# A change to a kernel

A Trainium2 kernel in raw Bass. Each change is traced through the code before it is run; then its result is given, and at the end why.

## The inputs

From the reference program:

~~~python
D_MODEL = 1024
BATCH = 1
SEQ = 512
DEPTH = 2
PLE_DIM = 256
MLA_HEADS = 8
MLA_NOPE = 64
MLA_ROPE = 32
MLA_V = 64
MLA_QK = MLA_NOPE + MLA_ROPE
MLA_Q_LORA = 384
MLA_KV_LORA = 128
ROPE_THETA = 10000.0
Q_BLOCK = 128
FNET_GROUPS = 4
GQA_Q_HEADS = 8
GQA_KV_HEADS = 2
GQA_GROUP = GQA_Q_HEADS // GQA_KV_HEADS
GQA_HEAD_DIM = 64
WINDOW = 128
WIN_BLOCK = 128
FFN_DIM = -(-8 * D_MODEL // (3 * 256)) * 256
RMS_EPS = 1e-6
IN_SPLITS = (MLA_Q_LORA, MLA_KV_LORA, MLA_ROPE,
             GQA_Q_HEADS * GQA_HEAD_DIM, GQA_KV_HEADS * GQA_HEAD_DIM, GQA_KV_HEADS * GQA_HEAD_DIM,
             D_MODEL, D_MODEL, D_MODEL)
IN_COLS = sum(IN_SPLITS)
DEPTH_2 = 1
CHUNK = 64
N_MEM = 256
BRANCH_WIDTH = 512
N_BRANCH = 3
LRU_WIDTH = BRANCH_WIDTH
LRU_BLOCKS = 8
LRU_BLOCK = LRU_WIDTH // LRU_BLOCKS
CONV_WIDTH = 4
LRU_C = 8.0
POOL_WIDTH = BRANCH_WIDTH
POOL_WINDOWS = (2, 4, 8, 16)
POOL_GROUPS = len(POOL_WINDOWS)
POOL_GROUP = POOL_WIDTH // POOL_GROUPS
ATT_HEADS = 8
def setup_inputs(seed=0):
    out = dict(first_inputs(seed))
    for name, value in second_inputs(seed + 1).items():
        if name != "x":
            out[name + "_2"] = value
    return out
def setup_inputs(seed=0):
    import zlib
    import numpy as np
    out = dict(_drawn_inputs(seed))
    spreads = {}
    factors = {'mla_q_norm': 3.863,
     'gqa_sink': 5.128,
     'g_mix_pre_2': 5.053,
     'lru_b_a_2': 8.0,
     'lru_b_x_2': 8.0,
     'pool_scale_2': 8.0,
     'b_gate_2': 8.0,
     'g_mix_post_2': 7.368,
     'g_mem_pre_2': 8.0,
     'g_mem_kv_2': 5.414,
     'g_mem_post_2': 28.584,
     'g_ffn_pre_2': 21.753,
     'g_ffn_post_2': 37.976}
    for name, (base, spread) in spreads.items():
        noise = np.random.default_rng([zlib.crc32(name.encode()), seed]).standard_normal(out[name].shape)
        drawn = base * np.exp(spread * noise) if base else spread * noise
        out[name] = __import__('jax').numpy.asarray(drawn.astype(out[name].dtype))
    for name, factor in factors.items():
        out[name] = (out[name] * factor).astype(out[name].dtype)
    return out
~~~

## The kernel

This version passes the check below. Parts that the changes do not touch are left out, as marked.

~~~python
from contextlib import ExitStack
import numpy as np
import concourse.bass as bass
from concourse import mybir
F32 = mybir.dt.float32
F32R = mybir.dt.float32r
I32 = mybir.dt.int32
ALU = mybir.AluOpType
ACT = mybir.ActivationFunctionType
AX_X = mybir.AxisListType.X
P = 128
S = 512
D = 1024
DEPTH = 2
KD = D // P
# ... lines 16 to 19 left out
MLA_QK = NOPE + ROPE
Q_LORA, KV_LORA = 384, 128
GROUPS = 4
GW = D // GROUPS
GH = GW // 2
UW = GW + 32
EVEN = S // 2 + 1
EPAD = EVEN + 1
ODD = S // 2
COS_AT = [0] + [S + EPAD * t for t in range(ST - 1)]
HEADS, KV_HEADS, HD = 8, 2, 64
FFN = 2816
KF = FFN // P
# ... lines 33 to 36 left out
BLK = 16
UC = BLK * P
# ... lines 39 to 49 left out
        at = m * (first + second)
# ... lines 51 to 59 left out
TILES = {
# ... lines 61 to 69 left out
    "gu": pair_tiles(8, 8, KF),
    "dn": down_tiles(),
# ... lines 72 to 85 left out
HALF = S // 2
def cols(half):
    return slice(half * HALF, half * HALF + HALF)
# ... lines 89 to 105 left out
    out, parts = [], 0
# ... lines 107 to 118 left out
def stage(name, A=0, **more):
# ... lines 120 to 152 left out
    at, out = dict.fromkeys(KINDS, 0), {}
# ... lines 154 to 158 left out
BASE1, TOTAL1 = bases(STAGES1)
# ... lines 160 to 172 left out
for _name, _w in (("ident", P), ("ones", P), ("window", 3 * P), ("freq", 1), ("phase", 1), ("head", 64),
                  ("mix_post", 8), ("mem_pre", 8), ("mem_kv", 8), ("mem_post", 8), ("ffn_pre", 8),
                  ("ffn_post", 8), ("conv_w", 16), ("conv_b", 4), ("b_a", 4), ("b_x", 4), ("a_param", 4),
                  ("pool", 4), ("per_slope", 4), ("b_gate", 24)):
    CST[_name] = _n
    _n += _w
# ... lines 179 to 184 stand in the diff
    def at(self, kind, stage_name, n):
        return self.layer * TOTAL1[kind] + (self.base[stage_name][kind] + n + AHEAD.get(kind, 0))
    def begun(self, kind, n):
        return self.layer * TOTAL1[kind] + n
    def raw(self, u):
        return (self.layer * (TOTAL1["U"] // 2) + (u // 2 + 1)) * 16
def block_kernel(nc, stream, xT, pT, memT, vec1, gains, cst, pos, out):
    with ExitStack() as ctx:
        def sem(name):
            return ctx.enter_context(nc.semaphore(name))
        def sb(name, kb, shape, dt=F32):
            return nc.alloc_sbuf_tensor_at(name, [P] + shape, dt, offset=MAP_AT + int(kb * KB))
        raw = [sb(f"raw{i}", 8 * i, [UC]) for i in range(2)]
        w_hi = [sb(f"w_hi{i}", 16 + 8 * i, [UC], F32R) for i in range(2)]
        w_lo = [sb(f"w_lo{i}", 32 + 8 * i, [UC], F32R) for i in range(2)]
        x = sb("x", 48, [KD, S])
        h_hi = sb("h_hi", 64, [KD, S], F32R)
        h_lo = sb("h_lo", 80, [KD, S], F32R)
        y = sb("y", 64, [KD, S])
        res = sb("res", 96, [4, S])
        sg = sb("sg", 104, [2, S])
        sq = sb("sq", 108, [2, S])
        rstd = sb("rstd", 112, [2, S])
# ... lines 208 to 220 left out
        def ar(name, kb, shape, dt=F32):
            return sb(name, AR + kb, shape, dt)
# ... lines 223 to 257 left out
        oa_lo = [ar(f"oa_lo{i}", 66 + 4 * i, [S], F32R) for i in range(4)]
        oc_hi = ar("oc_hi", 80, [4, S], F32R)
# ... lines 260 to 272 stand in the diff
        prob_gqa = prob1 + [ar("prob_gqa3", 24, [S])]
        rope_t = [sb("rope_t0", 104, [S]), sb("rope_t1", 106, [S])]
# ... lines 275 to 341 left out
        bank = [ctx.enter_context(nc.psum_tensor(f"bank{i}", [P, S], F32)) for i in range(8)]
# ... lines 343 to 346 left out
        SCORES, TURNED, VALUES = bank[4:6], bank[6], bank[7]
        ident = cst_sb[:, CST["ident"]:CST["ident"] + P]
        ones = cst_sb[:, CST["ones"]:CST["ones"] + P]
        def cc(name, j=0, lo=0, hi=P):
            return cst_sb[lo:hi, CST[name] + j:CST[name] + j + 1]
        def vv(name, j=0):
            return vec[:, VEC1[name] + j:VEC1[name] + j + 1]
        raw_ready = [sem("raw_ready0"), sem("raw_ready1")]
        hi_ready = sem("hi_ready")
        lo_ready = sem("lo_ready")
        tile_done = sem("tile_done")
        part_done = sem("part_done")
        act_took = sem("act_took")
        tile_free = sem("tile_free")
# ... lines 361 to 372 left out
        gated = sem("gated")
        res_ready = sem("res_ready")
        res_hi = sem("res_hi")
        res_split = sem("res_split")
# ... lines 377 to 409 left out
        vw_turned = sem("vw_turned")
        idx_done = sem("idx_done")
# ... lines 412 to 418 stand in the diff
        PP_WITH = [(0, 1), (2, 3), (4,), (5,), (6,), (7,), (), ()]
        Q_SLOTS, MLA_STEPS, NEAR_STEPS = 7, 36, 6
# ... lines 421 to 436 left out
        ATT = {
# ... lines 438 to 465 left out
        NORMS = {
# ... lines 467 to 476 left out
        MERGED = {1: (merged1, m_hi1, m_lo1), 2: (merged2, m_hi2, m_lo2)}
# ... lines 478 to 491 left out
        def _(pe):
            def mac(ps, w, bb, ncol, xh, xl, start, stop, swap=False):
                return mac_at(ps, w_hi[w][:, bb * P:bb * P + ncol], w_lo[w][:, bb * P:bb * P + ncol], xh, xl, start, stop, swap)
# ... lines 495 to 505 left out
                    pe.wait_ge(tile_free, c.at("T", st, n - 3))
# ... lines 507 to 564 left out
            def down(c, a_need):
                st = "dn"
                u0 = c.base[st]["U"]
                for u in range(12):
                    pair, part = u // 3, u % 3
                    pe.wait_ge(lo_ready, c.at("U", st, u + 1))
                    ks = range(8 * part, min(8 * part + 8, KF))
                    for q in range(2):
                        n = 2 * pair + q
                        ps = free_bank(c, st, n) if part == 0 else bank[(c.base[st]["T"] + n) % 4]
# ... lines 575 to 582 stand in the diff
                            mm.then_inc(part_done, 1)
                project_sum(c, "dn", act_took, "A")
            def square_sum(ready, value, src, start, stop, ps=None):
                pe.wait_ge(ready, value)
                ps = SS_BANK if ps is None else ps
                nc.tensor.matmul(ps[:, 0:src.shape[-1]], ones, src, start=start, stop=stop).then_inc(ss_done, 1)
# ... lines 589 to 591 left out
            def direct_sum(c, st, half):
                pe.wait_ge(sq_added, c.at("AD", st, 3))
                pe.wait_ge(act_took, c.at("A", st, 6 + 2 * half))
                parts = [sq_acc[:, cols(half)]] + [sq[:, j, cols(half)] for j in range(2)] + [res[:, half, cols(j)] for j in range(2)]
# ... lines 596 to 624 left out
            def begin(c, st, turn):
                u0 = c.base[st]["U"]
                if turn == 0:
                    pe.wait_ge(lo_ready, c.at("U", st, 1))
                    hi, lo = home(c, u0)
                    two = [free_bank(c, st, n) for n in range(2)]
# ... lines 631 to 772 left out
            def last_units(c, st, hi, lo, sums_at):
                u0, seen = c.base[st]["U"], TILES[st][3][-1] // BLK
# ... lines 775 to 791 left out
            def first_units(c, st, norm_st, before):
                u0 = c.base[st]["U"]
                for half in range(2):
                    at = cols(half)
                    for p in range(2):
# ... lines 797 to 799 left out
                        hi, lo = home(c, u0 + p)
# ... lines 801 to 811 left out
                        mm.then_inc(tile_done, 1)
            def gate_up(c, before):
# ... lines 814 to 828 stand in the diff
                pe.wait_ge(lo_ready, c.at("U", "four1", 1))
                u = c.base["four1"]["U"] % 2
                for n in range(16):
                    g, t = n // ST, n % ST
                    ps = free_bank(c, "four1", n)
                    for j in range(2):
                        k = 2 * g + j
                        if t == 0:
                            pe.wait_ge(res_split, c.at("R", "norm1", k + 1))
# ... lines 838 to 841 left out
                def even_sum(ps, uh, ul, stop):
                    for t in range(ST):
                        w, n = u2 % 2, S if t == 0 else EPAD
                        wh, wl = w_hi[w][:, COS_AT[t]:COS_AT[t] + n], w_lo[w][:, COS_AT[t]:COS_AT[t] + EPAD]
# ... lines 846 to 850 left out
                    pe.wait_ge(tile_free, c.at("T", "four1", 4 * g + 4))
# ... lines 852 to 865 left out
                pe.wait_ge(tile_free, c.at("T", "four1", 16))
# ... lines 867 to 889 left out
                            pe.wait_ge(tile_free, c.at("T", "four2", g + 2))
# ... lines 891 to 903 left out
                pe.wait_ge(tile_free, c.at("T", "uq", 16))
# ... lines 905 to 937 left out
                        pe.wait_ge(tile_free, c.at("T", "z2", 9))
# ... lines 939 to 995 left out
        def unit_steps(st, evac, split, first=0):
# ... lines 997 to 1011 left out
        def _(act):
# ... lines 1013 to 1024 left out
                    act.wait_ge(tile_done if kind == "T" else part_done, c.at(kind, st, n))
# ... lines 1026 to 1034 left out
            def stage_loop(c, st, evac, first=0):
                unit_steps(st, evac, lambda u: split_unit(c, st, u), first)
            def take_hi(c, st, n, a, dst, func=ACT.Copy, src=None, **kw):
                act.wait_ge(tile_done, c.at("T", st, n + 1))
# ... lines 1039 to 1042 left out
                act.wait_ge(tile_done, c.at("T", st, n + 1))
                nc.scalar.activation(dst, bank[(c.base[st]["T"] + n) % 4][:, 0:width], ACT.Copy).then_inc(tile_free, 1)
# ... lines 1045 to 1107 left out
                act.wait_ge(tile_done, c.at("T", st, n + 1))
# ... lines 1109 to 1150 left out
                        act.wait_ge(tile_free, c.at("T", st, n - 2))
# ... lines 1152 to 1155 left out
                            act.wait_ge(tile_free, c.at("T", st, n - 1))
                        act.wait_ge(tile_done, c.at("T", st, n + 1))
# ... lines 1158 to 1165 left out
            def attention(c, st, sink=False, also=None):
# ... lines 1167 to 1173 left out
                for t in range(len(items) + LAG):
# ... lines 1175 to 1186 left out
                    if t < len(items):
# ... lines 1188 to 1193 left out
                        src = a["prob"][t % 4] if a["biased"] else SCORES[t % 2]
# ... lines 1195 to 1215 left out
            def output_hi(c, st, i):
                a = ATT[st]
                act.wait_ge(head_done, c.at("H", st, (i + 1) * (ST if a["per_tile"] == 2 else 1)))
                nc.scalar.activation(a["o"](i)[0], VALUES[:, :], ACT.Copy).then_inc(o_hi_ready, 1)
            def gate_up(c):
                st = "gu"
                u0 = c.base[st]["U"]
                act.preload_act_table(ACT.Silu)
# ... lines 1224 to 1242 stand in the diff
            def load_next_gains(row):
                act.dma_start(g_in[:, :], gains[bass.ds(row, 1)].rearrange("a p n -> (a p) n")).then_inc(gain_loaded, 16)
# ... lines 1245 to 1247 left out
            act.wait_ge(raw_ready[0], 16)
            nc.scalar.activation(w_hi[0][:, :], raw[0][:, :], ACT.Copy).then_inc(hi_ready, 1)
# ... lines 1250 to 1254 left out
            act.wait_ge(raw_ready[1], 16)
            nc.scalar.activation(second[0][:, :], raw[1][:, :], ACT.Copy).then_inc(hi_ready, 1)
            log_table()
            act.wait_ge(tile_done, Counts(BASE1, 0).at("T", "z1a", 2))
# ... lines 1259 to 1269 left out
                    act.wait_ge(tile_done, c.at("T", "four1", n + 1))
# ... lines 1271 to 1287 left out
                        act.wait_ge(tile_done, c.at("T", "four2", n + 1))
# ... lines 1289 to 1302 left out
                        act.wait_ge(tile_done, c.at("T", "z1", 2))
# ... lines 1304 to 1333 left out
                        act.wait_ge(tile_free, c.at("T", "am", n - 2))
# ... lines 1335 to 1343 left out
                act.wait_ge(tile_free, c.at("T", "pp", 0))
                for m in range(KD):
                    for n in PP_WITH[m]:
                        act.wait_ge(tile_done, c.at("T", "pp", n + 1))
# ... lines 1348 to 1352 left out
                    act.wait_ge(tile_free, c.at("T", "ple", n - 1))
# ... lines 1354 to 1362 left out
                        act.wait_ge(tile_free, c.at("T", "ple", n + 1))
# ... lines 1364 to 1442 left out
                        act.wait_ge(tile_free, c.at("T", "lru", 4))
                    act.wait_ge(tile_done, c.at("T", "lru", n + 1))
# ... lines 1445 to 1464 left out
                    act.wait_ge(tile_done, c.at("T", "bm2", 16))
# ... lines 1466 to 1506 left out
        def _(dve):
# ... lines 1508 to 1531 left out
            def low_part(s):
                nc.vector.tensor_tensor(w_lo[s][:, :], raw[s][:, :], w_hi[s][:, :].bitcast(F32), ALU.subtract).then_inc(lo_ready, 1)
            def stage_loop(c, st, evac, first=0):
                unit_steps(st, evac, lambda u: split_unit(c, st, u), first)
            def ps_of(c, st, n):
                return bank[(c.base[st]["T"] + n) % 4]
# ... lines 1538 to 1540 left out
            def copy_out(c, st, n, a, dst, src, wait_act=True):
                if wait_act:
                    dve.wait_ge(act_took, c.at("A", st, a + 1))
                else:
                    dve.wait_ge(tile_done, c.at("T", st, n + 1))
                nc.vector.tensor_copy(dst, src(ps_of(c, st, n))).then_inc(tile_free, 1)
            def scale_out(c, st, n, dst, factor):
                dve.wait_ge(tile_done, c.at("T", st, n + 1))
                nc.vector.tensor_scalar(dst, ps_of(c, st, n)[:, :], factor, None, ALU.mult).then_inc(tile_free, 1)
            def pass_on(c, st, n):
                dve.wait_ge(tile_free, c.at("T", st, n))
# ... lines 1552 to 1579 left out
                        dve.wait_ge(tile_done, c.at("T", st, n + 1))
# ... lines 1581 to 1586 left out
            def post(c, before, st, which, gain, src, also=None, lo=None, lo_now=KD):
                g = vv if which == 1 else cc
                dve.wait_ge(rms_ready, c.at("N", st, 1))
                for m in range(KD + 2):
                    if m < KD:
                        if m >= 2:
                            dve.wait_ge(x_ready, c.at("X", st, m - 1))
                        nc.vector.scalar_tensor_tensor(out=sg[:, m % 2, :], in0=src[:, m, :], scalar=g(gain, m),
                                                       in1=POST_RSTD[:, :], op0=ALU.mult, op1=ALU.mult).then_inc(post_ready, 1)
                    if m == SPLIT_AT.get(before):
                        split_unit(c, before, SPLIT_LATER[before])
                    if also is not None:
                        also(m)
                    if lo is not None and 0 <= m - 2 < lo_now:
                        lo(m - 2)
                if lo is not None:
                    for m in range(lo_now, KD):
                        lo(m)
            def post_shared(c, before, st, which, gain, src):
                g = vv if which == 1 else cc
                dve.wait_ge(rms_ready, c.at("N", st, 1))
                for m in range(KD):
                    i = m // 2
                    if m % 2 == 0 and i >= 1:
                        dve.wait_ge(x_ready, c.at("X", st, i))
                    elif i >= 1:
                        dve.wait_ge(x_summed, c.at("XV", st, i))
                    ins = nc.vector.scalar_tensor_tensor(out=sg[:, m % 2, :], in0=src[:, m, :], scalar=g(gain, m),
                                                         in1=POST_RSTD[:, :], op0=ALU.mult, op1=ALU.mult)
                    if m % 2 == 0:
                        ins.then_inc(post_ready, 1)
                    else:
                        link(ins)
                        nc.vector.tensor_tensor(x[:, m, :], x[:, m, :], sg[:, m % 2, :], ALU.add).then_inc(x_summed, 1)
                split_unit(c, before, SPLIT_LATER[before])
# ... lines 1622 to 1675 left out
                    dve.wait_ge(tile_done, c.at("T", st, n + 1))
# ... lines 1677 to 1688 left out
                        dve.wait_ge(tile_free, c.at("T", st, n + 1))
# ... lines 1690 to 1706 left out
            def split_piece(c, st, u, piece):
# ... lines 1708 to 1710 left out
                ins = nc.vector.tensor_tensor(w_lo[v % 2][:, at], raw[v % 2][:, at], w_hi[v % 2][:, at].bitcast(F32), ALU.subtract)
                if piece == 1:
                    ins.then_inc(lo_ready, 1)
            def attention(c, st, bias=None, sink=False, also=None):
# ... lines 1715 to 1717 left out
                for t in range(len(items) + 2):
                    if t < len(items):
# ... lines 1720 to 1722 left out
                        src = SCORES[t % 2]
                        if a["biased"]:
                            if t >= 4:
                                dve.wait_ge(turned, c.at("I", st, t - 3))
                            src = a["prob"][t % 4]
                            tile, factor = bias(h, b)
# ... lines 1729 to 1757 left out
            def output_lo(c, st, i):
                hi, lo = ATT[st]["o"](i)
                dve.wait_ge(o_hi_ready, c.at("O", st, i + 1))
# ... lines 1761 to 1767 stand in the diff
                        ps = ps_of(c, st, 2 * half + p)
# ... lines 1769 to 1797 stand in the diff
                link(nc.vector.tensor_tensor(dst, rope_t[0][64:96, :], rope_t[1][64:96, :], ALU.add))
            def first_low(v, hi, lo):
                dve.wait_ge(hi_ready, v + 1)
                nc.vector.tensor_tensor(lo[:, :], raw[v][:, :], hi[:, :].bitcast(F32), ALU.subtract).then_inc(lo_ready, 1)
            first_low(0, w_hi[0], w_lo[0])
            for m in range(KD):
                dve.wait_ge(raw_hi, 2 * m + 2)
                nc.vector.scalar_tensor_tensor(out=raw_x_lo[:, m, :], in0=x[:, m, :], scalar=g_in[:, m:m + 1],
                                               in1=raw_x_hi[:, m, :].bitcast(F32), op0=ALU.mult, op1=ALU.subtract).then_inc(raw_split, 2)
# ... lines 1807 to 1809 left out
            nc.vector.tensor_tensor(sq_x[:, 0:2, :], sq_x[:, 0:2, :], sq_x[:, 2:4, :], ALU.add).then_inc(x_halved, 2)
# ... lines 1811 to 1813 left out
            def first_block(L):
# ... lines 1815 to 1853 left out
                        dve.wait_ge(tile_done, c.at("T", "z1", 1))
# ... lines 1855 to 1879 left out
                dve.wait_ge(tile_free, c.at("T", "uq", 16))
# ... lines 1881 to 1903 left out
                def add_am(n):
                    if n % 2 == 1:
                        m = n // 2
                        r = rstd[:, m % 2, :]
                        dve.wait_ge(act_took, c.at("A", "am", m + 1))
                        dve.wait_ge(tile_done, c.at("T", "am", n + 1))
                        nc.vector.scalar_tensor_tensor(out=r, in0=sg[:, m % 2, :], scalar=1.0, in1=ps_of(c, "am", n)[:, :],
                                                       op0=ALU.add, op1=ALU.mult).then_inc(tile_free, 2)
                        dve.wait_ge(tile_free, c.at("T", "am", n + 1))
# ... lines 1913 to 1918 left out
                project(c, "dn")
                def x_lo(m):
                    dve.wait_ge(raw_hi, c.at("W", "xple", m + 1))
# ... lines 1922 to 1928 stand in the diff
                    dve.wait_ge(tile_free, c.at("T", "ple", n))
                    if n < 4:
                        part, by = e[:, n, :], sg[:, n % 2, :]
                    else:
                        half = (n - 4) // 2
                        two = in_turn(half)[n % 2]
# ... lines 1935 to 1974 left out
                dve.wait_ge(tile_free, c.at("T", "z2", 4 - j // 2))
# ... lines 1976 to 2030 left out
                            dve.wait_ge(tile_free, c.at("T", "z2", 14))
# ... lines 2032 to 2063 left out
                dve.wait_ge(tile_free, c.at("T", "lru", 12))
# ... lines 2065 to 2102 left out
            for half in range(2):
                dve.wait_ge(rms_ready, c.at("N", "normh", half + 1))
                for p in range(2):
                    dve.wait_ge(tile_done, c.at("T", "mq", 2 * half + p + 1))
                    for g in range(2):
                        ins = nc.vector.scalar_tensor_tensor(out=mq[:, 2 * p + g, cols(half)], in0=ps_of(c, "mq", 2 * half + p)[:, cols(g)],
                                                             scalar=-ATT["mem"]["scale"], in1=rstd[:, 0, cols(half)],
                                                             op0=ALU.mult, op1=ALU.mult)
                    ins.then_inc(tile_free, 1)
                if half == 0:
                    for u in range(2):
                        split_unit(c, "mq", u)
            attention(c, "mem")
# ... lines 2116 to 2122 stand in the diff
                pool.wait_ge(res_hi, c.at("R", st, m + 1))
                nc.gpsimd.tensor_tensor(dst, src, hi.bitcast(F32), ALU.subtract).then_inc(res_split, 1)
            def norm_begun(c):
                for m in range(KD):
                    split_lo(c, "norm1", m, h_lo[:, m, :], res[:, (c.base["norm1"]["R"] + m) % 4, :], h_hi[:, m, :])
            def norm(c, st, which):
                _, _, hi, lo, width = NORMS[which][st]
                for m in range(KD):
                    r = c.base[st]["R"] + m
                    split_lo(c, st, m, lo[:, m, :], res[:, r % 4, 0:width], hi[:, m, :])
            def merged_lo(c, which):
                _, hi, lo = MERGED[which]
                for m in range(KD):
# ... lines 2136 to 2147 stand in the diff
                    if j >= 2:
                        pool.wait_ge(sq_added, c.at("AD", st, j - 1))
                    nc.gpsimd.tensor_tensor(sq_acc, sq[:, 0, :] if j == 1 else sq_acc, sq[:, j % 2, :], ALU.add).then_inc(sq_added, 1)
            def half_squares(c, st, half, ready=act_took, kind="A"):
                for j in range(2):
                    pool.wait_ge(ready, c.at(kind, st, 5 + 2 * half))
                    pool.wait_ge(sq_added, c.at("AD", st, 3 + j + 2 * half))
                    nc.gpsimd.tensor_tensor(sq_acc[:, cols(half)], sq_acc[:, cols(half)], sq[:, j, cols(half)], ALU.add).then_inc(sq_added, 1)
# ... lines 2156 to 2194 left out
                    pool.wait_ge(tile_free, c.at("T", "uq", 9 + pair))
                else:
                    pool.wait_ge(tile_free, c.at("T", "uq", 9 + pair))
# ... lines 2198 to 2210 left out
                pool.wait_ge(tile_free, c.at("T", st, tiles))
                split_near(kdup_hi[kv][:, :], kdup_lo[:, kv, :], kdup[:, kv, :])
            def split_near_queries(c, pair, st, tiles):
                pool.wait_ge(tile_free, c.at("T", st, tiles))
# ... lines 2215 to 2220 left out
                        pool.wait_ge(tile_free, c.at("T", "uq", h + 1))
# ... lines 2222 to 2257 left out
            pool.wait_ge(tile_done, c.at("T", "z2", 4))
# ... lines 2259 to 2276 left out
    at = [0]
# ... lines 2278 to 2283 left out
    def cut(w, k, lo, n=P):
        return w[k * P:(k + 1) * P, lo:lo + n]
    def column(w, lo, k=KD):
# ... lines 2287 to 2319 left out
        two = np.zeros((P, 2 * UC), f32)
# ... lines 2321 to 2338 left out
        first, rest = np.arange(GH), np.concatenate([[GH], np.arange(GW - 1, GH, -1)])
# ... lines 2340 to 2436 left out
    half = ROPE // 2
# ... lines 2438 to 2473 left out
~~~

## The check

Each version is built for the chip and then run in the instruction-level simulator with its race detector on. The run must end, and the outputs must be finite and agree with the reference within bounds. A version can fail by a data race, a semaphore race, a deadlock, NaN or inf, wrong values, a read of memory that it has not written, or a refusal by the build. The simulator fills memory that was never written with NaN and refuses most reads of bytes that still belong to an earlier tile.

## Change 1, to the kernel above

~~~diff
--- before.py
+++ after.py
@@ -179,6 +179,15 @@
 NCST = _n
 KB = 1024
 MAP_AT = 2304
+PLAIN = 4
+SEVENS = KF - PLAIN
+A_NOW = 8
+PRODUCTS = 7
+P_GATE, P_GATE2, P_ALL, P_UP, P_COLUMN, P_MORE, P_UP2 = range(PRODUCTS)
+PIECES = {P_GATE: 0, P_ALL: 1, P_UP: 2, P_COLUMN: 3}
+PIECE_NEEDED = {P_ALL: 1, P_COLUMN: 2, P_MORE: 3, P_UP2: 4}
+OPERANDS = [P_GATE, P_GATE2, P_MORE, P_UP, P_COLUMN, P_ALL, P_UP2]
+SUMS = {P_UP: 1, P_ALL: 2, P_COLUMN: 3, P_MORE: 4}
 class Counts:
     def __init__(self, base, layer):
         self.base, self.layer = base, layer
@@ -260,13 +269,22 @@
         oc_lo = ar("oc_lo", 0, [4, S], F32R)
         m_hi1 = ar("m_hi1", 24, [KD, S], F32R)
         m_lo1 = ar("m_lo1", 40, [KD, S], F32R)
-        a_hi = ar("a_hi", 0, [KF, S], F32R)
-        a_lo = ar("a_lo", 44, [KF, S], F32R)
+        a_hi0 = ar("a_hi0", 0, [A_NOW, S], F32R)
+        a_lo0 = ar("a_lo0", 16, [A_NOW, S], F32R)
+        a_val = sb("a_val", 64, [KF - A_NOW, S])
+        a_hi1 = ar("a_hi1", 60, [KF - A_NOW, S], F32R)
+        a_lo1 = sb("a_lo1", 64, [KF - A_NOW, S], F32R)
+        half_val = ar("half_val", 32, [PRODUCTS, KD // 2, HALF])
+        half_lo = ar("half_lo", 32, [PRODUCTS, KD // 2, HALF], F32R)
+        half_hi = ar("half_hi", 60, [PRODUCTS, KD // 2, HALF], F32R)
+        late_first = ar("late_first", 84, [KD // 2, HALF])
+        parts = sb("parts", 108, [4, HALF])
+        y_down = ar("y_down", 32, [KD, S])
         e = ar("e", 0, [KD, S])
         sq8 = ar("sq8", 66, [KD, S])
         p_f = ar("p_f", 89.5, [2, S])
-        p_hi = sb("p_hi", 88, [2, S], F32R)
-        p_lo = sb("p_lo", 92, [2, S], F32R)
+        p_hi = ar("p_hi", 48, [2, S], F32R)
+        p_lo = ar("p_lo", 52, [2, S], F32R)
         pT1 = sb("pT1", 96, [ST, S])
         prob1 = [sb("prob1_0", 108, [S]), sb("prob1_1", 110, [S]), ar("prob1_2", 46, [S])]
         prob_mla = prob1 + [sb("prob_mla3", 112, [S])]
@@ -412,7 +430,34 @@
         idx_relu = sem("idx_relu")
         idx_added = sem("idx_added")
         out_done = sem("out_done")
+        half_ready = sem("half_ready")
+        half_rounded = sem("half_rounded")
+        half_split = sem("half_split")
+        sum_ready = sem("sum_ready")
+        factor_hi = sem("factor_hi")
+        factor_ready = sem("factor_ready")
+        product_done = sem("product_done")
+        piece_taken = sem("piece_taken")
+        gate_ready = sem("gate_ready")
+        up_ready = sem("up_ready")
         block = ctx.enter_context(nc.Block())
+        def sevens(c, v, n, per):
+            return (c.layer * SEVENS + v - PLAIN) * per + n
+        def factor(c, v, i, of):
+            w = of[(c.base["gu"]["U"] + i // 4) % 2]
+            return w[:, i % 4 * 4 * P:(i % 4 + 1) * 4 * P]
+        def raw_quarter(c, v, i):
+            return raw[(c.base["gu"]["U"] + v) % 2][:, i * 4 * P:(i + 1) * 4 * P]
+        def factor_value(c, v, i):
+            if i in (P_GATE, P_GATE2, P_UP2):
+                return raw_quarter(c, v, {P_GATE: 0, P_GATE2: 1, P_UP2: 3}[i])
+            return {P_UP: res[:, 2, :], P_ALL: res[:, 3, :], P_COLUMN: raw_quarter(c, v, 2), P_MORE: rstd[:, 1, :]}[i]
+        def chain_banks(v):
+            return bank[4 + 2 * (v % 2)], bank[5 + 2 * (v % 2)]
+        def a_parts(k):
+            if k < A_NOW:
+                return a_hi0[:, k, :], a_lo0[:, k, :]
+            return a_hi1[:, k - A_NOW, :], a_lo1[:, k - A_NOW, :]
         def slope(h):
             return 2.0 ** (-8.0 * (h + 1) / HEADS)
         VC_AT = 18
@@ -575,8 +620,8 @@
                         for k in ks:
                             if u == 0 and q == 0 or k >= 16 and u == 2 and q == 0 or k >= 8 and u == 1 and q == 0:
                                 pe.wait_ge(res_split, a_need(k))
-                            mm = mac(ps[:, :], (u0 + u) % 2, 8 * q + k % 8, P, a_hi[:, k, :], a_lo[:, k, :],
-                                     k == 0, k == KF - 1)
+                            ah, al = a_parts(k)
+                            mm = mac(ps[:, :], (u0 + u) % 2, 8 * q + k % 8, P, ah, al, k == 0, k == KF - 1)
                         if part == 2:
                             mm.then_inc(tile_done, 1)
                         elif q == 1:
@@ -814,15 +859,42 @@
                 st = "gu"
                 u0, t0 = c.base[st]["U"], c.base[st]["T"]
                 first_units(c, st, "norm2", before)
-                with pe.Fori(1, KF // 2) as i:
-                    for p in range(2):
-                        pe.wait_ge(lo_ready, c.at("U", st, p + 1) + i * 2)
-                        for g in range(2):
-                            pe.wait_ge(tile_free, c.at("T", st, 2 * p + g - 3) + i * 4)
-                            for k in range(KD):
-                                mm = mac(bank[(t0 + 2 * p + g) % 4][:, :], (u0 + p) % 2, 8 * g + k, P,
-                                         h_hi[:, k, :], h_lo[:, k, :], k == 0, k == KD - 1)
-                            mm.then_inc(tile_done, 1)
+                for v in range(2, PLAIN):
+                    pe.wait_ge(lo_ready, c.at("U", st, v + 1))
+                    for g in range(2):
+                        pe.wait_ge(tile_free, c.at("T", st, 2 * v + g - 3))
+                        for k in range(KD):
+                            mm = mac(bank[(t0 + 2 * v + g) % 4][:, :], (u0 + v) % 2, 8 * g + k, P,
+                                     h_hi[:, k, :], h_lo[:, k, :], k == 0, k == KD - 1)
+                        mm.then_inc(tile_done, 1)
+                pe.wait_ge(half_split, PRODUCTS * (c.layer + 1))
+                for v in range(PLAIN, KF):
+                    seven_products(c, v)
+            def seven_products(c, v):
+                st = "gu"
+                one, other = chain_banks(v)
+                into = {P_GATE2: other[:, HALF:S], P_UP: other[:, 0:HALF], P_MORE: other[:, 0:HALF]}
+                if v >= PLAIN + 2:
+                    pe.wait_ge(tile_free, c.at("T", st, 2 * (v - 2) + 2))
+                for i in range(PRODUCTS):
+                    if i == P_UP2:
+                        pe.wait_ge(lo_ready, c.at("U", st, v + 1))
+                    else:
+                        pe.wait_ge(factor_ready, sevens(c, v, i + 1, 6))
+                    if i in PIECE_NEEDED:
+                        pe.wait_ge(piece_taken, sevens(c, v, PIECE_NEEDED[i], 4))
+                    ps = into.get(i, one[:, 0:HALF])
+                    wh, wl = factor(c, v, i, w_hi), factor(c, v, i, w_lo)
+                    for k in range(KD // 2):
+                        b = slice(k * P, k * P + P)
+                        opens, on = k == 0 and i in (P_GATE, P_GATE2, P_UP), i not in (P_GATE, P_GATE2, P_UP)
+                        nc.tensor.matmul(ps, wh[:, b], half_hi[:, i, k, :], start=opens, stop=False, skip_group_check=on)
+                        nc.tensor.matmul(ps, wh[:, b], half_lo[:, i, k, :], start=False, stop=False, skip_group_check=on)
+                        mm = nc.tensor.matmul(ps, wl[:, b], half_hi[:, i, k, :], start=False, stop=k == KD // 2 - 1, skip_group_check=on)
+                    if i == P_UP2:
+                        mm.then_inc(tile_done, 2)
+                    else:
+                        mm.then_inc(product_done, 1)
             def first_block(L):
                 c = Counts(BASE1, L)
                 begin(c, "z1a", L)
@@ -1224,19 +1296,63 @@
                 act.wait_ge(tile_free, c.at("T", st, 4))
                 for p in range(2):
                     nc.scalar.activation(sg[:, p, :], sg[:, p, :], ACT.Silu).then_inc(act_took, 1)
-                for p in range(2):
-                    act.wait_ge(gated, c.at("G", st, p + 1))
-                    nc.scalar.activation(a_hi[:, p, :], res[:, p, :], ACT.Copy).then_inc(res_hi, 1)
-                with act.Fori(1, KF // 2) as i:
-                    for p in range(2):
-                        act.wait_ge(tile_free, c.at("T", st, 2 * p + 1) + i * 4)
-                        nc.scalar.activation(sg[:, p, :], sg[:, p, :], ACT.Silu).then_inc(act_took, 1)
-                        act.wait_ge(gated, c.at("G", st, p + 1) + i * 2)
-                        nc.scalar.activation(a_hi[:, bass.ds(i * 2 + p, 1), :].rearrange("p a s -> p (a s)"), res[:, p, :], ACT.Copy).then_inc(res_hi, 1)
-                        act.wait_ge(tile_done, c.at("T", st, 2 * p + 2) + i * 4)
-                        v = (u0 + p) % 2
-                        act.wait_ge(raw_ready[v], c.raw(u0 + p + 2) + i * 16)
-                        nc.scalar.activation(w_hi[v][:, :], raw[v][:, :], ACT.Copy).then_inc(hi_ready, 1)
+                def gated_hi(v):
+                    act.wait_ge(gated, c.at("G", st, v + 1))
+                    src = res[:, v % 2, :] if v < A_NOW else a_val[:, v - A_NOW, :]
+                    nc.scalar.activation(a_parts(v)[0], src, ACT.Copy).then_inc(res_hi, 1)
+                def round_factor(v, i):
+                    if i in SUMS:
+                        act.wait_ge(sum_ready, sevens(c, v, SUMS[i], 4))
+                    else:
+                        act.wait_ge(raw_ready[(u0 + v) % 2], c.raw(u0 + v))
+                    ins = nc.scalar.activation(factor(c, v, i, w_hi), factor_value(c, v, i), ACT.Copy)
+                    ins.then_inc(hi_ready if i == P_UP2 else factor_hi, 1)
+                def down_unit(u):
+                    v = u0 + KF + u
+                    act.wait_ge(raw_ready[v % 2], c.raw(v))
+                    nc.scalar.activation(w_hi[v % 2][:, :], raw[v % 2][:, :], ACT.Copy).then_inc(hi_ready, 1)
+                def silu(v):
+                    nc.scalar.activation(sg[:, v % 2, :], sg[:, v % 2, :], ACT.Silu).then_inc(act_took, 1)
+                gated_hi(0)
+                gated_hi(1)
+                for n, i in enumerate(OPERANDS):
+                    act.wait_ge(half_ready, PRODUCTS * c.layer + n + 1)
+                    nc.scalar.activation(half_hi[:, i, :, :], half_val[:, i, :, :], ACT.Copy).then_inc(half_rounded, 1)
+                for v in range(2, PLAIN):
+                    act.wait_ge(tile_free, c.at("T", st, 2 * v + 1))
+                    silu(v)
+                    gated_hi(v)
+                    act.wait_ge(tile_done, c.at("T", st, 2 * v + 2))
+                    if v >= PLAIN - 2:
+                        for i in (range(4), range(4, PRODUCTS))[v - (PLAIN - 2)]:
+                            round_factor(PLAIN, i)
+                for v in range(PLAIN, KF):
+                    for i in range(PRODUCTS):
+                        if i == P_UP2:
+                            act.wait_ge(tile_done, c.at("T", st, 2 * v + 2))
+                        else:
+                            act.wait_ge(product_done, sevens(c, v, i + 1, 6))
+                        if i in PIECES:
+                            if v > PLAIN and i == P_GATE:
+                                act.wait_ge(gate_ready, sevens(c, v, 0, 1))
+                            if v > PLAIN and i == P_UP:
+                                act.wait_ge(up_ready, sevens(c, v, 0, 1))
+                            if v > PLAIN and i == P_COLUMN:
+                                act.wait_ge(gated, c.at("G", st, v))
+                            ps = chain_banks(v)[1 if i == P_UP else 0]
+                            nc.scalar.activation(parts[:, PIECES[i], :], ps[:, 0:HALF], ACT.Copy).then_inc(piece_taken, 1)
+                        if v + 1 < KF:
+                            round_factor(v + 1, i)
+                        elif i == P_UP:
+                            down_unit(0)
+                        if i == P_ALL and PLAIN <= v - 1 < A_NOW:
+                            gated_hi(v - 1)
+                        if i == P_MORE:
+                            act.wait_ge(gate_ready, sevens(c, v, 1, 1))
+                            silu(v)
+                down_unit(1)
+                for v in range(A_NOW, KF):
+                    gated_hi(v)
             def project(c, st):
                 log_table()
                 stage_loop(c, st, lambda n: squares_of_psum(c, st, n))
@@ -1761,7 +1877,56 @@
                 nc.vector.tensor_tensor(lo, VALUES[:, :], hi.bitcast(F32), ALU.subtract).then_inc(o_split, 1)
             def gate_up(c):
                 st = "gu"
-                t0, u0 = c.base[st]["T"], c.base[st]["U"]
+                u0 = c.base[st]["U"]
+                def normed_half(dst, first, half):
+                    g = (vv if c.base is BASE1 else cc)
+                    for k in range(KD // 2):
+                        ins = nc.vector.scalar_tensor_tensor(out=dst[:, k, :], in0=x[:, first + k, cols(half)], scalar=g("ffn_pre", first + k),
+                                                             in1=rstd[:, 0, cols(half)], op0=ALU.mult, op1=ALU.mult)
+                    return ins
+                def flat(i):
+                    return half_val[:, i, :, :]
+                def mix_halves():
+                    n = PRODUCTS * c.layer
+                    dve.wait_ge(half_ready, n + 3)
+                    nc.vector.tensor_tensor(flat(P_UP), flat(P_GATE), late_first[:, :, :], ALU.subtract).then_inc(half_ready, 1)
+                    nc.vector.tensor_tensor(flat(P_COLUMN), flat(P_MORE), late_first[:, :, :], ALU.subtract).then_inc(half_ready, 1)
+                    dve.wait_ge(half_ready, n + 4)
+                    nc.vector.scalar_tensor_tensor(out=flat(P_ALL), in0=flat(P_UP), scalar=-1.0, in1=flat(P_MORE),
+                                                   op0=ALU.mult, op1=ALU.subtract).then_inc(half_ready, 1)
+                    dve.wait_ge(half_ready, n + 6)
+                    nc.vector.scalar_tensor_tensor(out=flat(P_UP2), in0=flat(P_ALL), scalar=-1.0, in1=flat(P_GATE2),
+                                                   op0=ALU.mult, op1=ALU.subtract).then_inc(half_ready, 1)
+                def half_low(n):
+                    i = OPERANDS[n]
+                    dve.wait_ge(half_rounded, PRODUCTS * c.layer + n + 1)
+                    nc.vector.tensor_tensor(half_lo[:, i, :, :], flat(i), half_hi[:, i, :, :].bitcast(F32), ALU.subtract).then_inc(half_split, 1)
+                def factor_low(v, i):
+                    if i == P_UP2:
+                        dve.wait_ge(hi_ready, c.at("U", st, v + 1))
+                    else:
+                        dve.wait_ge(factor_hi, sevens(c, v, i + 1, 6))
+                    ins = nc.vector.tensor_tensor(factor(c, v, i, w_lo), factor_value(c, v, i), factor(c, v, i, w_hi).bitcast(F32), ALU.subtract)
+                    ins.then_inc(lo_ready if i == P_UP2 else factor_ready, 1)
+                def gate_half(v, i):
+                    dve.wait_ge(product_done, sevens(c, v, i + 1, 6))
+                    dve.wait_ge(piece_taken, sevens(c, v, 1 if i == P_GATE2 else 2, 4))
+                    other = chain_banks(v)[1]
+                    if i == P_GATE2:
+                        nc.vector.tensor_tensor(sg[:, v % 2, 0:HALF], other[:, HALF:S], parts[:, PIECES[P_GATE], :], ALU.add)
+                    else:
+                        nc.vector.tensor_tensor(sg[:, v % 2, HALF:S], other[:, 0:HALF], parts[:, PIECES[P_ALL], :], ALU.add).then_inc(gate_ready, 1)
+                def multiply(v):
+                    dve.wait_ge(act_took, c.at("A", st, v + 1))
+                    dve.wait_ge(tile_done, c.at("T", st, 2 * v + 2))
+                    if v < A_NOW:
+                        dve.wait_ge(res_split, c.at("R", st, v - 1))
+                    dst = res[:, v % 2, :] if v < A_NOW else a_val[:, v - A_NOW, :]
+                    nc.vector.scalar_tensor_tensor(out=dst[:, 0:HALF], in0=chain_banks(v)[0][:, 0:HALF], scalar=-1.0,
+                                                   in1=sg[:, v % 2, 0:HALF], op0=ALU.mult, op1=ALU.mult).then_inc(tile_free, 2)
+                    dve.wait_ge(up_ready, sevens(c, v, 1, 1))
+                    nc.vector.scalar_tensor_tensor(out=dst[:, HALF:S], in0=parts[:, PIECES[P_COLUMN], :], scalar=-1.0,
+                                                   in1=sg[:, v % 2, HALF:S], op0=ALU.mult, op1=ALU.mult).then_inc(gated, 1)
                 for half in range(2):
                     dve.wait_ge(rms_ready, c.at("N", "norm2", half + 1))
                     for p in range(2):
@@ -1769,29 +1934,55 @@
                         dve.wait_ge(tile_done, c.at("T", st, 2 * half + p + 1))
                         nc.vector.tensor_tensor(sg[:, p, cols(half)], ps[:, cols(0)], rstd[:, 0, cols(half)], ALU.mult)
                         nc.vector.tensor_tensor(res[:, p, cols(half)], ps[:, cols(1)], rstd[:, 0, cols(half)], ALU.mult).then_inc(tile_free, 1)
+                        if half == 1 and p == 0:
+                            normed_half(late_first[:, :, :], 0, 1)
+                            normed_half(half_val[:, P_MORE, :, :], KD // 2, 1).then_inc(half_ready, 1)
                     if half == 0:
                         split_unit(c, st, 0)
+                        normed_half(half_val[:, P_GATE, :, :], 0, 0).then_inc(half_ready, 1)
+                        normed_half(half_val[:, P_GATE2, :, :], KD // 2, 0).then_inc(half_ready, 1)
                 dve.wait_ge(tile_free, c.at("T", st, 4))
                 for p in range(2):
                     dve.wait_ge(act_took, c.at("A", st, p + 1))
                     nc.vector.tensor_tensor(res[:, p, :], res[:, p, :], sg[:, p, :], ALU.mult).then_inc(gated, 1)
                 dve.wait_ge(gated, c.at("G", st, 2))
                 split_unit(c, st, 1)
-                with dve.Fori(1, KF // 2) as i:
-                    for p in range(2):
-                        dve.wait_ge(tile_done, c.at("T", st, 2 * p + 1) + i * 4)
-                        dve.wait_ge(lo_ready, c.at("U", st, p + 1) + i * 2)
-                        nc.vector.tensor_tensor(sg[:, p, :], bank[(t0 + 2 * p) % 4][:, :], rstd[:, 0, :], ALU.mult).then_inc(tile_free, 1)
-                        dve.wait_ge(tile_done, c.at("T", st, 2 * p + 2) + i * 4)
-                        dve.wait_ge(res_split, c.at("R", st, p - 1) + i * 2)
-                        nc.vector.tensor_tensor(res[:, p, :], bank[(t0 + 2 * p + 1) % 4][:, :], rstd[:, 0, :], ALU.mult).then_inc(tile_free, 1)
-                        dve.wait_ge(tile_free, c.at("T", st, 2 * p + 2) + i * 4)
-                        dve.wait_ge(act_took, c.at("A", st, p + 1) + i * 2)
-                        nc.vector.tensor_tensor(res[:, p, :], res[:, p, :], sg[:, p, :], ALU.mult).then_inc(gated, 1)
-                        dve.wait_ge(hi_ready, c.at("U", st, p + 3) + i * 2)
-                        low_part((u0 + p) % 2)
+                mix_halves()
+                for v in range(2, PLAIN):
+                    ps = [ps_of(c, st, 2 * v + g) for g in range(2)]
+                    dve.wait_ge(tile_done, c.at("T", st, 2 * v + 1))
+                    nc.vector.tensor_tensor(sg[:, v % 2, :], ps[0][:, :], rstd[:, 0, :], ALU.mult).then_inc(tile_free, 1)
+                    if v == 2:
+                        for n in range(4):
+                            half_low(n)
+                    dve.wait_ge(tile_done, c.at("T", st, 2 * v + 2))
+                    dve.wait_ge(res_split, c.at("R", st, v - 1))
+                    nc.vector.tensor_tensor(res[:, v % 2, :], ps[1][:, :], rstd[:, 0, :], ALU.mult).then_inc(tile_free, 1)
+                    dve.wait_ge(tile_free, c.at("T", st, 2 * v + 2))
+                    dve.wait_ge(act_took, c.at("A", st, v + 1))
+                    nc.vector.tensor_tensor(res[:, v % 2, :], res[:, v % 2, :], sg[:, v % 2, :], ALU.mult).then_inc(gated, 1)
+                    if v < PLAIN - 2:
+                        dve.wait_ge(hi_ready, c.at("U", st, v + 3))
+                        low_part((u0 + v) % 2)
+                    else:
+                        for i in (range(4), range(4, PRODUCTS))[v - (PLAIN - 2)]:
+                            factor_low(PLAIN, i)
+                for v in range(PLAIN, KF):
+                    for i in range(PRODUCTS):
+                        if i == P_GATE and v > PLAIN:
+                            multiply(v - 1)
+                        if i in (P_GATE2, P_MORE):
+                            gate_half(v, i)
+                        if v + 1 < KF:
+                            factor_low(v + 1, i)
+                        elif i == P_UP:
+                            dve.wait_ge(hi_ready, c.at("U", st, KF + 1))
+                            low_part((u0 + KF) % 2)
+                multiply(KF - 1)
+                dve.wait_ge(hi_ready, c.at("U", st, KF + 2))
+                low_part((u0 + KF + 1) % 2)
             def project(c, st):
-                stage_loop(c, st, lambda n: copy_out(c, st, n, n, y[:, n, :], lambda ps: ps[:, :]))
+                stage_loop(c, st, lambda n: copy_out(c, st, n, n, y_down[:, n, :], lambda ps: ps[:, :]))
             def rotate(ps, dst, last):
                 link(nc.vector.tensor_tensor(rope_t[0][64:96, :], ps[64:96, :], cs[64:96, :], ALU.mult))
                 link(nc.vector.tensor_tensor(rope_t[1][64:96, :], ps[96:P, :], cs[96:P, :], ALU.mult))
@@ -1922,7 +2113,7 @@
                     if m == 4:
                         dve.wait_ge(tile_done, c.at("T", "pp", 8))
                     nc.vector.tensor_tensor(h_lo[:, m, :], x[:, m, :], h_hi[:, m, :].bitcast(F32), ALU.subtract).then_inc(raw_split, 1)
-                post(c, "dn", "post2", 1, "ffn_post", y, lo=x_lo)
+                post(c, "dn", "post2", 1, "ffn_post", y_down, lo=x_lo)
                 split_unit(c, "pp", 0)
                 def gate_ple(n):
                     dve.wait_ge(act_took, c.at("A", "ple", n + 1))
@@ -2116,7 +2307,7 @@
             project_norm(c, "mo", "postm", 2, "mem_post", "norm2")
             gate_up(c)
             project(c, "dn")
-            post_shared(c, "dn", "post2", 2, "ffn_post", y)
+            post_shared(c, "dn", "post2", 2, "ffn_post", y_down)
         @block.gpsimd
         def _(pool):
             def split_lo(c, st, m, dst, src, hi):
@@ -2136,12 +2327,54 @@
                     r = c.base["cm"]["R"] + m
                     split_lo(c, "cm", m, lo[:, m, :], res[:, r % 4, :], hi[:, m, :])
             def gate_up(c):
-                with pool.Fori(0, KF // 2) as i:
-                    for p in range(2):
-                        pool.wait_ge(res_hi, c.at("R", "gu", p + 1) + i * 2)
-                        nc.gpsimd.tensor_tensor(a_lo[:, bass.ds(i * 2 + p, 1), :].rearrange("p a s -> p (a s)"), res[:, p, :],
-                                                a_hi[:, bass.ds(i * 2 + p, 1), :].rearrange("p a s -> p (a s)").bitcast(F32),
-                                                ALU.subtract).then_inc(res_split, 1)
+                st = "gu"
+                u0 = c.base[st]["U"]
+                def gated_lo(v):
+                    pool.wait_ge(res_hi, c.at("R", st, v + 1))
+                    src = res[:, v % 2, :] if v < A_NOW else a_val[:, v - A_NOW, :]
+                    hi, lo = a_parts(v)
+                    nc.gpsimd.tensor_tensor(lo, src, hi.bitcast(F32), ALU.subtract).then_inc(res_split, 1)
+                def half_low(n):
+                    i = OPERANDS[n]
+                    pool.wait_ge(half_ready, PRODUCTS * (c.layer + 1))
+                    pool.wait_ge(half_rounded, PRODUCTS * c.layer + n + 1)
+                    nc.gpsimd.tensor_tensor(half_lo[:, i, :, :], half_val[:, i, :, :], half_hi[:, i, :, :].bitcast(F32),
+                                            ALU.subtract).then_inc(half_split, 1)
+                def weight_sum(v, i):
+                    gate, gate2, up, up2 = [raw_quarter(c, v, n) for n in range(4)]
+                    one, two = {P_UP: (up, up2), P_ALL: (factor_value(c, v, P_UP), gate), P_COLUMN: (gate, up),
+                                P_MORE: (factor_value(c, v, P_ALL), gate2)}[i]
+                    pool.wait_ge(raw_ready[(u0 + v) % 2], c.raw(u0 + v))
+                    if v > PLAIN and i != P_COLUMN:
+                        pool.wait_ge(factor_ready, sevens(c, v - 1, i + 1, 6))
+                    if SUMS[i] > 1:
+                        pool.wait_ge(sum_ready, sevens(c, v, SUMS[i] - 1, 4))
+                    nc.gpsimd.tensor_tensor(factor_value(c, v, i), one, two, ALU.add).then_inc(sum_ready, 1)
+                pool.wait_ge(tile_done, c.at("T", st, 2))
+                for i in SUMS:
+                    weight_sum(PLAIN, i)
+                gated_lo(0)
+                gated_lo(1)
+                for n in range(4, PRODUCTS):
+                    half_low(n)
+                for v in range(2, PLAIN):
+                    gated_lo(v)
+                for i in SUMS:
+                    weight_sum(PLAIN + 1, i)
+                for v in range(PLAIN, KF):
+                    if PLAIN <= v - 1 < A_NOW:
+                        gated_lo(v - 1)
+                    if v + 2 < KF:
+                        weight_sum(v + 2, P_UP)
+                        weight_sum(v + 2, P_ALL)
+                    pool.wait_ge(piece_taken, sevens(c, v, 4, 4))
+                    first, column = parts[:, PIECES[P_UP], :], parts[:, PIECES[P_COLUMN], :]
+                    nc.gpsimd.tensor_tensor(column, column, first, ALU.add).then_inc(up_ready, 1)
+                    if v + 2 < KF:
+                        weight_sum(v + 2, P_COLUMN)
+                        weight_sum(v + 2, P_MORE)
+                for v in range(A_NOW, KF):
+                    gated_lo(v)
             def add_squares(c, st, ready, kind):
                 for j in range(1, KD - 1):
                     pool.wait_ge(ready, c.at(kind, st, j + 1))
~~~

### Trace

1. Hunks in order.
- Constants: `PLAIN = 4`, `SEVENS = 18`, `A_NOW = 8`, seven products.
- SBUF: `a_hi`/`a_lo` split into `a_hi0`, `a_lo0`, `a_hi1`, `a_lo1`, `a_val`; new `half_*`, `late_first`, `parts`, `y_down`; `p_hi`/`p_lo` moved to the arena.
- Ten new semaphores; `factor`, `raw_quarter`, `chain_banks` (banks 4 to 7).
- PE: `down` reads `a_parts`; units 4 to 21 run `seven_products`.
- ScalarE, VectorE, GpSimd: `gate_up` rewritten; the `Fori` loops and their waits go.
- `project`, `post`, `post_shared` use `y_down`.

2. Map in KiB per partition, arena offsets. `a_hi0` 0 to 16, `a_lo0` 16 to 32, `half_val`/`half_lo` 32 to 60, `half_hi` 60 to 88, `a_hi1` 60 to 88, `late_first` 84 to 88, `y_down` 32 to 48. The old `a_lo` ended at 88, so nothing grows. `a_val`/`a_lo1` take 64 to 92 over `h_hi` and `h_lo`; `parts` lies on `sq`. `late_first` shares bytes with `half_hi[:, P_UP2]`. That slice is written last in `OPERANDS`, after `half_ready` n+7, which follows `dve.wait_ge(half_ready, n + 6)` and so both readers of `late_first`. Ordered.

3. `half_ready`, layer 0. Increments: `P_GATE` 1, `P_GATE2` 2, `P_MORE` 3, `P_UP` 4, `P_COLUMN` 5, `P_ALL` 6, `P_UP2` 7, which is the order of `OPERANDS`. One engine increments it.

4. `half_split` comes from VectorE (n = 0 to 3) and GpSimd (n = 4 to 6). The only wait is `pe.wait_ge(half_split, PRODUCTS * (c.layer + 1))`, the full 7, so no mix of increments meets it early. The split is in place: `half_lo` overwrites `half_val`. Does VectorE `half_low(1)` overwrite `P_GATE2` while the last instruction of `mix_halves` still reads `flat(P_GATE2)`? Its wait is `half_rounded` 2, which implies only `half_ready` 2. Both run on VectorE, whose queue the Trainium skill, "PSUM — Partial Sum Buffer", calls strict FIFO; this is a write after a read. The `sg` write between them waits on `tile_done` 5 only. A weak spot, not a shown race. GpSimd's `half_low` waits for the full `half_ready` count.

5. `raw` buffers. `factor(c, v, i, of)` ignores `v`: products 0 to 3 sit in `w[u0 % 2]`, 4 to 6 in the other. `hi_ready` and `lo_ready` still rise once per unit, at `P_UP2`. `weight_sum(v, P_COLUMN)` overwrites quarter 2 of `raw` in place after `sum_ready` covers `P_UP`, its other reader. All readers of unit v's `raw` finish before `lo_ready` v+1: VectorE `factor_low(v, P_UP2)` comes last. The DMA issuer's wait is left out; if it refills on `lo_ready`, the earlier `factor_low` reads are ahead in queue order.

6. Start-up of unit 4. GpSimd: `tile_done` 2, then `weight_sum(4, ...)` waits `raw_ready` for unit 4. `raw[u0 % 2]` held unit 2, split by `split_unit(c, st, 0)` after half 0. That does not depend on GpSimd, so no cycle. But `gated_lo(0)` comes after these sums, and VectorE at v = 2 needs `res_split` 1 and PE only `lo_ready` 3; the chain resolves. `weight_sum(4, P_UP)` writes `res[:, 2]`, `P_ALL` writes `res[:, 3]`, `P_MORE` writes `rstd[:, 1]`; earlier users are left out.

7. Plain units. VectorE v = 2 writes `sg[:, 0]`; the old `lo_ready` wait is gone, but `dve.wait_ge(gated, c.at("G", st, 2))` covers the last reader. ScalarE `round_factor(4, 0..3)` overwrites `w_hi[u0 % 2]` after `tile_done` 6, the end of unit 2; factors 4 to 6 after `tile_done` 8. Is GpSimd's `weight_sum(5, P_UP)` safe on `res[:, 2]`? It waits `factor_ready` at `sevens(4, 4, 6)` = 4, reached by `factor_low(4, P_UP)`. Closed.

8. Steady state, v = 4. ScalarE `round_factor(5, i)` follows `product_done` i+1 (`tile_done` 10 for `P_UP2`), so PE has left that quarter; `factor_low` follows `factor_hi` (`hi_ready` for `P_UP2`). Bank `one`: `P_GATE` opens, ScalarE copies (`piece_taken` 1), `P_ALL` waits for 1, copy gives 2, `P_COLUMN` waits for 2, copy gives 4, `P_UP2` waits for 4, `multiply` reads after `tile_done`. No other `start` touches `one`, so accumulation holds.

9. Bank `other`. `P_GATE2` writes columns 256 to 511 with `start`; VectorE `gate_half(v, P_GATE2)` reads them after `product_done` 2. `P_UP` then writes columns 0 to 255 of the same bank. Does it wait for that read? The read has no `then_inc`. `P_UP` (i = 3) is not in `PIECE_NEEDED`; its only wait is `factor_ready` at `sevens(c, v, 4, 6)`. For v = 4 that is 4, given by `factor_low(4, 3)` in the plain loop at v = 2; for v = 5 it is 10, given by `factor_low(5, 3)` during unit 4. Both precede the read. `P_ALL`'s `piece_taken` 1 is ScalarE's copy of `one`. So nothing orders the PE write of `P_UP` after the VectorE read of `other`. The Trainium skill, "PSUM — Partial Sum Buffer", states that two engines on one bank and quadrant collide even at disjoint columns, and both use all 128 partitions. VectorE reaches this read late: at v = 4 it first does `factor_low(5, 0)`, which waits on ScalarE's rounding and the load of unit 5, while PE has only `P_ALL` between. The pair is unordered in every unit.

10. The same bank, other pairs. ScalarE's copy of `P_UP` waits `product_done` 4 and `up_ready` of the previous unit; it too has no order against VectorE's read of columns 256 to 511, a read against a read in one bank. `P_MORE` waits `piece_taken` 3 only, again unordered with that read. Reuse at v+2 is closed by `tile_free` 2v+2 from `multiply`, issued behind both `gate_half` reads.

11. `parts`. Piece 0 of v = 5 waits `gate_ready` 1, after its reader. Piece 1 follows it on ScalarE. Piece 2 waits `up_ready`, piece 3 waits `gated` 5 from `multiply(4)`. Closed.

12. Algebra. With gate weights g1, g2, up weights u1, u2 and halves A, B (first tokens), C, D (second tokens): `one` after `P_ALL` is g1·A + (u1+u2+g1)(C−A−D); `other` is (u1+u2)(A−C) + (u1+u2+g1+g2)D. Their sum is g1·C + g2·D, the gate for the second half. Up, second half: `one` plus (g1+u1)(D−C) plus (u1+u2)(A−C) gives −u1·C − u2·D, negated by `scalar=-1.0`. Up, first half: adding u2(A−C+D−B) to that `one` gives −u1·A − u2·B. The values are right.

13. Tail. `a_hi1` is written over `half_hi` after ScalarE has waited `tile_done` 44. `a_val` over `h_hi` starts at v = 8, long after unit 3. `res_hi`, `res_split` and `gated` each total 22. `y_down` over `p_hi` does not overlap (32 to 48 against 48 to 56); the writers of `p_hi` are left out.

14. Weighing. Counts, aliases and algebra hold; no deadlock shows. First met, at v = 4 of layer 0, is bank `other`: the `P_UP` matmul and ScalarE's copy are unordered against VectorE's `gate_half(v, P_GATE2)` read. The columns are disjoint, so a check by address alone would see nothing, which leaves room for a pass. By bank it is a conflict, and the forecast is a data race.

Verdict before the run: it fails with a data race (chance of passing: 35 in 100).

### Result

The version failed with a data race.

~~~text
PsumBankConflict: PSUM bank conflict (core 0): DVE READ(bank5) and the earlier PE WRITE(bank5) both use PSUM bank 5, partitions 0-31, and nothing orders them: the earlier instruction is PE instruction #2800 and engine DVE is only synchronized with PE instructions through #2778.
Prior Instruction I-3538 :  PE Matmult out=[dt.float32@bank5_set:[[512, 128], [1, 256]]] in=[dt.float32r@half_hi_133_set+3840:[[7168, 128], [1, 256]], dt.float32r@w_hi1_52_set+1920:[[2048, 128], [1, 128]]] start_tensor_calc=False stop_tensor_calc=False tile_size=(128, 128) tile_position=(0, 0) 
Current Instruction I-24012 : DVE TensorTensor wait:S[piece_taken]>=1 out=[dt.float32@sg_60_set:[[1024, 128], [1, 256]]] in=[dt.float32@bank5_set+256:[[512, 128], [1, 256]], dt.float32@parts_135_set:[[1024, 128], [1, 256]]] op=AluOpType.add 
~~~

## Trying a fix

Step 9 found it: I-24012 is `gate_half(4, P_GATE2)` reading `bank5_set+256`; I-3538 is `P_UP`'s write at k = 3, PE #2800. DVE's #2778 fits `P_GATE2`'s last matmul, 22 earlier. The read must signal, and `P_UP` must wait.

~~~diff
--- before.py
+++ after.py
@@ -882,4 +882,6 @@
                     else:
                         pe.wait_ge(factor_ready, sevens(c, v, i + 1, 6))
+                    if i == P_UP:
+                        pe.wait_ge(gate_ready, sevens(c, v, 1, 2))
                     if i in PIECE_NEEDED:
                         pe.wait_ge(piece_taken, sevens(c, v, PIECE_NEEDED[i], 4))
@@ -1335,5 +1337,5 @@
                         if i in PIECES:
                             if v > PLAIN and i == P_GATE:
-                                act.wait_ge(gate_ready, sevens(c, v, 0, 1))
+                                act.wait_ge(gate_ready, sevens(c, v, 0, 2))
                             if v > PLAIN and i == P_UP:
                                 act.wait_ge(up_ready, sevens(c, v, 0, 1))
@@ -1349,5 +1351,5 @@
                             gated_hi(v - 1)
                         if i == P_MORE:
-                            act.wait_ge(gate_ready, sevens(c, v, 1, 1))
+                            act.wait_ge(gate_ready, sevens(c, v, 2, 2))
                             silu(v)
                 down_unit(1)
@@ -1914,5 +1916,5 @@
                     other = chain_banks(v)[1]
                     if i == P_GATE2:
-                        nc.vector.tensor_tensor(sg[:, v % 2, 0:HALF], other[:, HALF:S], parts[:, PIECES[P_GATE], :], ALU.add)
+                        nc.vector.tensor_tensor(sg[:, v % 2, 0:HALF], other[:, HALF:S], parts[:, PIECES[P_GATE], :], ALU.add).then_inc(gate_ready, 1)
                     else:
                         nc.vector.tensor_tensor(sg[:, v % 2, HALF:S], other[:, 0:HALF], parts[:, PIECES[P_ALL], :], ALU.add).then_inc(gate_ready, 1)
~~~

`gate_ready` now rises twice per unit, on VectorE alone; PE waits for the first rise before `P_UP`, ScalarE for both. That also orders ScalarE's `P_UP` copy and `P_MORE` after the read. No cycle appears: the read needs PE only through `P_GATE2` of its unit, and `factor_low(v + 1, P_GATE)` needs only `P_GATE`'s product and loaded weights. The remaining risk is a hidden fault in the tail, likely around the unprinted writers of `p_hi`. Chance of passing: 77 in 100.

The patched version passed the check.

The pass, not run on a chip, confirms that the read of `other` and `P_UP` are now ordered. The patch cures the fault; it gives up the overlap of that read with `P_UP`. No other printed place needs it. The forecast's "needs only `P_GATE`'s product and loaded weights" is false: after v = 4 ScalarE first waits `gate_ready` of earlier units, which adds no cycle. Its remark on `p_hi` guessed at left-out lines.

## Why change 1 failed

The rule is in the message and in the Trainium skill, "PSUM — Partial Sum Buffer": two engines must be ordered per bank and quadrant, even at disjoint columns. That page reports error 1004 and wrong read data when such accesses overlap in time, so a run on a chip would go wrong whenever these two overlap (not run). Before the change each tile had a whole bank, and `tile_free` held its next write until the old tile was read.

The trace in hindsight. Step 9 decided it. The run settles the doubt of step 14: the check goes by bank, not by address.

Step 10 says "`P_MORE` waits `piece_taken` 3 only"; it also waits `factor_ready` at `sevens(c, v, 6, 6)`, 6 at v = 4. That increment precedes the read, so the pair was still unordered. In the patched version the wait on `gate_ready` before `P_UP` orders both further pairs of step 10. Step 11's "waits `gate_ready` 1" is right for the change; in the patched version the count is 2.

Step 6 says "PE only `lo_ready` 3"; at v = 2 PE also waits `tile_free` 1 and 2, which VectorE raises in the first half, so no cycle follows.

Step 2 heads its list "arena offsets", but the 64 to 92 of `a_val` and `a_lo1` counts from the start of the map, since both come from `sb`, not `ar`. Step 4's weak spot remains in the patched version; the pass shows that the check accepts it and settles nothing about the chip. Steps 5, 6 and 13 rested on left-out lines: the refill wait, `split_unit`, the earlier users of `res` and `rstd`, the writers of `p_hi`.

To carry over. When a change packs two products into different columns of one PSUM bank, list every TensorE write and every ScalarE or VectorE read or write of that bank, and find an order through semaphores between each pair on different engines that shares a quadrant. A read with no `then_inc` that is followed by a matmul into the other half is the place to test first.
